# A change to a kernel

A Trainium2 kernel in raw Bass. Each change is traced through the code before it is run; then its result is given, and at the end why.

## The inputs

From the reference program:

~~~python
D_MODEL = 1024
BATCH = 1
SEQ = 512
DEPTH = 1
HG_HEADS = 4
HG_DIM = 128
HG_WIDTH = HG_HEADS * HG_DIM
HG_CHUNK = 64
AT_HEADS = 8
AT_KV_GROUPS = 2
AT_HEAD_DIM = 64
AT_WIDTH = AT_HEADS * AT_HEAD_DIM
AT_KV_WIDTH = AT_KV_GROUPS * AT_HEAD_DIM
Q_LORA = 256
IDX_HEADS = 8
IDX_DIM = 64
TOPK_MAX = 256
Q_BLOCK = 128
REL_BUCKETS = 32
REL_MAX_DIST = 128
D_FF = 4 * D_MODEL
EPS = 1e-6
IN_WIDTHS = (HG_WIDTH, HG_WIDTH, HG_WIDTH, HG_WIDTH,
             Q_LORA, AT_KV_WIDTH, AT_KV_WIDTH,
             IDX_DIM, IDX_HEADS,
             D_MODEL, D_MODEL)
IN_COLS = sum(IN_WIDTHS)
kernel_name = "hybrid_hgrn2_dsa_gated_block"
_drawn_inputs = setup_inputs
def setup_inputs(seed: int = 0) -> dict:
    key = jax.random.key(seed)
    ks = jax.random.split(key, 20)
    f32 = jnp.float32
    def w(k, shape, fan_in):
        return jax.random.normal(k, shape, f32) * (fan_in ** -0.5)
    def gain(k, shape):
        return 1.0 + 0.02 * jax.random.normal(k, shape, f32)
    return {
        "x": jax.random.normal(ks[0], (BATCH, SEQ, D_MODEL), f32),
        "attn_norm_g": gain(ks[1], (DEPTH, D_MODEL)),
        "w_in": w(ks[2], (DEPTH, D_MODEL, IN_COLS), D_MODEL),
        "hgrn_lb_logits": jax.random.normal(ks[3], (DEPTH + 1, HG_WIDTH), f32),
        "hgrn_norm_g": gain(ks[4], (DEPTH, HG_WIDTH)),
        "w_up_hgrn": w(ks[5], (DEPTH, HG_WIDTH, D_MODEL), HG_WIDTH),
        "q_norm_g": gain(ks[6], (DEPTH, Q_LORA)),
        "w_uq": w(ks[7], (DEPTH, Q_LORA, AT_WIDTH), Q_LORA),
        "w_iq": w(ks[8], (DEPTH, Q_LORA, IDX_HEADS * IDX_DIM), Q_LORA),
        "idx_k_norm_g": gain(ks[9], (DEPTH, IDX_DIM)),
        "idx_k_norm_b": 0.02 * jax.random.normal(ks[10], (DEPTH, IDX_DIM), f32),
        "rel_bias": 0.5 * jax.random.normal(ks[11], (REL_BUCKETS, AT_HEADS), f32),
        "w_up_attn": w(ks[12], (DEPTH, AT_WIDTH, D_MODEL), AT_WIDTH),
        "w_o": w(ks[13], (DEPTH, D_MODEL, D_MODEL), D_MODEL),
        "mlp_norm_g": gain(ks[14], (DEPTH, D_MODEL)),
        "w_mlp_in": w(ks[15], (DEPTH, D_MODEL, D_FF), D_MODEL),
        "w_mlp_out": w(ks[16], (DEPTH, D_FF, D_MODEL), D_FF),
        "final_norm_g": gain(ks[17], (D_MODEL,)),
    }
def setup_inputs(seed=0):
    import zlib
    import numpy as np
    out = dict(_drawn_inputs(seed))
    spreads = {}
    factors = {'hgrn_norm_g': 8.0,
     'q_norm_g': 6.429,
     'idx_k_norm_g': 6.682,
     'idx_k_norm_b': 7.197,
     'mlp_norm_g': 3.286,
     'final_norm_g': 2.863}
    for name, (base, spread) in spreads.items():
        noise = np.random.default_rng([zlib.crc32(name.encode()), seed]).standard_normal(out[name].shape)
        drawn = base * np.exp(spread * noise) if base else spread * noise
        out[name] = __import__('jax').numpy.asarray(drawn.astype(out[name].dtype))
    for name, factor in factors.items():
        out[name] = (out[name] * factor).astype(out[name].dtype)
    return out
~~~

## The kernel

This version passes the check below. Parts that the changes do not touch are left out, as marked.

~~~python
from contextlib import ExitStack
import numpy as np
import concourse.bass as bass
from concourse import mybir
F32 = mybir.dt.float32
F32R = mybir.dt.float32r
I32 = mybir.dt.int32
ALU = mybir.AluOpType
ACT = mybir.ActivationFunctionType
AX = mybir.AxisListType
P = 128
T = 512
D = 1024
NT = T // P
KD_ = D // P
HG = 4
# ... lines 17 to 19 left out
AH, DH = 8, 64
GR = 2
QL = 256
IH = 8
# ... lines 24 to 26 left out
EPS = 1e-6
# ... lines 28 to 30 left out
SLAB = 1024
SLOTS = 4
# ... lines 33 to 37 left out
NPLAN = len(PLAN)
FB = 512
NFB = F // FB
# ... lines 41 to 49 left out
TI = T - P
BT_LEN = P + WIN
def build(nc, x, slabs, vecs, consts, onehot, rel_bias, final_g, out):
    with ExitStack() as ctx:
        at = [0]
        base = 16512
        def place(name, off_kb, cols, dt=F32, rows=P):
# ... lines 57 to 60 left out
        whi = [place(f"whi{s}", 16 + 4 * s, SLAB, F32R) for s in range(SLOTS)]
        wlo = [place(f"wlo{s}", 32 + 4 * s, SLAB, F32R) for s in range(SLOTS)]
# ... lines 63 to 119 left out
        acc = {p: place(f"acc{p}", 104 + 4 * i, SLAB) for i, p in enumerate((2, 3, 6, 4, 5))}
        hf32 = place("hf32", 104, KD_ * T)
        d1 = place("d1", 145, SLAB)
# ... lines 123 to 128 left out
        fg = place("fg", 199.5, D)
# ... lines 130 to 143 left out
        mhalf = small[:, 216:220]
# ... lines 145 to 147 left out
        ssf, rsf = small[:, 234:238], small[:, 238:242]
        ssh = small[:, 255:256]
        ssg, r2y, nr2y = small[:, 242:246], small[:, 246:250], small[:, 0:4]
# ... lines 151 to 153 left out
        bank = [ctx.enter_context(nc.psum_tensor(f"bank{b}", [P, 512], F32)) for b in range(8)]
# ... lines 155 to 160 left out
        hi_done, lo_done, lod_done, slab_used = sem("hi_done"), sem("lo_done"), [sem(f"lod_done{q}") for q in range(SLOTS)], sem("slab_used")
        full = [sem(f"full{b}") for b in range(8)]
        free = [sem(f"free{b}") for b in range(8)]
        const_in, fg_in, y_in, out_done = sem("const_in"), sem("fg_in"), sem("y_in"), sem("out_done")
# ... lines 165 to 172 left out
        S = {n: sem(n) for n in names.split()}
        SQ_X, SQ_CQ, SQ_HG, SQ_Y, SQ_F = 0, NT, 2 * NT, 2 * NT + 4 * HG, 3 * NT + 4 * HG
# ... lines 175 to 319 left out
        MB2 = [uses[4 + t] + 1 for t in range(NT)]
        by_count, seen = {}, 0
        for n, (kind, j) in enumerate(PLAN):
# ... lines 323 to 326 left out
        BY_DMA = range(n_hg, n_gb + 6)
        NLO = NPLAN - len(BY_DMA) - 1
        def split_done(n):
# ... lines 330 to 333 left out
            return lo_done, n + 1 - sum(m in BY_DMA or m == 1 for m in range(n))
        def used_up(n):
# ... lines 336 to 338 left out
            return full[b], u + 1
        NST = NFB - 2
        WPB = 14
        W0 = 4 + 7
        def ring(j):
            return (NPLAN + j) % SLOTS
        UP_BANK = (3, 2, 3, 2, 3, 0, 3)
        PBANKS = ((4, 5), (6, 7), (0, 1), (2, 3), (0, 1), (2, 3), (0, 1))
        KEPT = (0, 1)
        USE_0 = [4, 4, 3, 3]
        USE_B = [4, 3, 4, 6]
        UP_OFF = (0, 0, 1, 1, 2, 0, 3)
# ... lines 351 to 357 stand in the diff
            return it * USE_B[b] + (MB + USE_0[b] + off)
        def up_use(q, it):
            return bank_use(UP_BANK[q], UP_OFF[q], it)
        def out_use(p, q, it):
            return bank_use(PBANKS[p][q], OUT_OFF[p, q], it)
        def product_full(p, q, it):
            b = PBANKS[p][q]
            return full[b], it + (MB2[b - 4] + 2) if p in KEPT else out_use(p, q, it) + 1
        def up_op(q, it):
            return it * WPB + (W0 + q + 1)
        def out_op(pos, it):
            at_ = pos if isinstance(it, int) and it < 0 else (1, 2, 3, 0, 4, 5, 6)[pos]
            return it * WPB + (W0 + 7 + at_ + 1)
        def last_op(k, it):
            return it * WPB + (W0 + 7 + k + 1)
        def raw_count(m, it):
            return it * 16 + 16 * ((NPLAN + m) // SLOTS + 2)
        def loop_blocks(eng, first, body, last):
            first()
            with eng.Fori(0, NST, 1) as it:
                body(it)
            last(NST)
# ... lines 380 to 384 left out
        def rows_hi(h):
            return slice(64 * (h % 2), 64 * (h % 2) + 64)
        def rows_lo(h):
            return slice(64 - 64 * (h % 2), 128 - 64 * (h % 2))
        def slab_view(t, s, kt):
            return t[s][:, :].rearrange("p (k c) -> p k c", k=kt)
# ... lines 391 to 425 left out
        hh3 = hh[:, :].rearrange("p (k t) -> p k t", k=4)
        hl3 = hl[:, :].rearrange("p (k t) -> p k t", k=4)
# ... lines 428 to 435 left out
        y3 = y[:, :].rearrange("p (t c) -> p t c", t=NT)
        ys3 = ys[:, :].rearrange("p (t c) -> p t c", t=NT)
# ... lines 438 to 452 left out
        out_t = out.rearrange("b (t p) d -> (b t) p d", p=P)
        block = ctx.enter_context(nc.Block())
        @block.sync
        def _(sp):
            for t in range(NT):
                if t == 2:
                    sp.dma_start(ident, consts[:, K_IDENT:K_IDENT + P]).then_inc(ident_in, 16)
                sp.dma_start(xs3[:, t, :], x_t[t]).then_inc(x_in[t], 16)
            sp.dma_start(vec[:, :], vecs).then_inc(vec_in, 16)
            def load(n):
                s = n % SLOTS
                if n >= SLOTS:
                    sp.wait_ge(*split_done(n - SLOTS))
                if n == SLOTS:
                    sp.wait_ge(S["lo1_done"], 1)
                sp.dma_start(raw[s][:, :], slabs[n]).then_inc(raw_in[s], 16)
# ... lines 469 to 473 left out
            def load_out(k, m, it):
                sp.dma_start(br[k][:, :], mlp_slab(m, it)).then_inc(br_in[k], 16)
# ... lines 476 to 479 left out
            def load_up(m, it):
                load_quarter(raw[ring(m)], m, it).then_inc(raw_in[ring(m)], 16)
            def load_sum(k, t, m, it):
                load_quarter(t, m, it).then_inc(sl_in[k], 16)
            def next_up(it):
                sp.wait_ge(lo_done, NLO + up_op(0, it))
                sp.wait_ge(us_in[3], it * 16 + 16)
                load_up(0, it + 1)
                sp.wait_ge(lo_done, NLO + up_op(1, it))
                sp.wait_ge(us_in[2], it * 16 + 16)
                load_sum(1, s1, 2, it + 1)
                sp.wait_ge(lo_done, NLO + up_op(2, it))
                sp.wait_ge(us_in[4], it * 16 + 16)
                load_sum(2, s2, 0, it + 1)
                sp.wait_ge(lo_done, NLO + up_op(3, it))
                load_sum(4, s4, 1, it + 1)
                sp.wait_ge(lo_done, NLO + up_op(4, it))
                load_up(2, it + 1)
                sp.wait_ge(lo_done, NLO + up_op(6, it))
                load_up(3, it + 1)
                load_up(1, it + 1)
            def next_out(it):
                sp.wait_ge(lo_done, NLO + out_op(2, it))
                load_out("11", 4, it + 1)
                sp.wait_ge(lo_done, NLO + out_op(5, it))
                load_out("22", 7, it + 1)
                sp.wait_ge(ds_in[4], it * 16 + 32)
                load_out("12", 6, it + 1)
                sp.wait_ge(lo_done, NLO + out_op(6, it))
# ... lines 509 to 511 left out
            sp.dma_start(cst[:, P:K_COLS], consts[:, P:K_COLS]).then_inc(const_in, 16)
            sp.dma_start(oneh[:, :], onehot).then_inc(const_in, 16)
            sp.dma_start(rb[:, :], rel_bias).then_inc(const_in, 16)
# ... lines 515 to 519 left out
            sp.wait_ge(full[b], u + 1)
            for k, m in (("12", 6), ("22", 7), ("11", 4), ("21", 5)):
                load_out(k, m, -1)
            for k, t, m in ((1, s1, 2), (2, s2, 0), (4, s4, 1)):
                load_sum(k, t, m, 0)
            for m in range(4):
                sp.wait_ge(lo_done, NLO + m + 1)
                load_up(m, 0)
            next_out(-1)
            with sp.Fori(0, NST, 1) as it:
                next_up(it)
# ... lines 531 to 543 stand in the diff
            pg = [0]
            def chain(ins):
                pg[0] += 1
                ins.then_inc(S["pool_step"], 1)
                pool.wait_ge(S["pool_step"], pg[0])
            def rsqrt_mean(dst, src, n, width):
                chain(pool.tensor_scalar(dst, src, 1.0 / width, EPS, ALU.mult, ALU.add))
                return pool.tensor_tensor(dst, dst, mhalf[:, 0:n], ALU.pow)
            chain(pool.memset(mhalf, -0.5))
            pool.memset(hA[:, :], 0.0).then_inc(S["a_zero"], 1)
            for t in range(NT):
                pool.wait_ge(S["sq_done"], SQ_X + t + 1)
                ss = ssx[:, t:t + 1]
                if t < NT - 1:
                    chain(pool.tensor_scalar(ss, ss, 1.0, EPS, ALU.mult, ALU.add))
                else:
                    pool.wait_ge(S["sqd_done"], 1)
                    chain(pool.tensor_tensor(ss, ss, ssx[:, NT:NT + 1], ALU.add))
                pool.tensor_tensor(rsx[:, t:t + 1], ss, mhalf[:, 0:1], ALU.pow).then_inc(S["rs_done"], 1)
            pool.wait_ge(lo_done, 1)
            pool.tensor_tensor(wlo[0][:, T:SLAB], raw[0][:, T:SLAB], whi[0][:, T:SLAB].bitcast(F32),
                               ALU.subtract).then_inc(S["lo1_done"], 1)
            pool.wait_ge(hi_done, 2)
            pool.tensor_tensor(wlo[1][:, :], raw[1][:, :], whi[1][:, :].bitcast(F32), ALU.subtract).then_inc(S["lo1_done"], 1)
            pool.wait_ge(lo_done, 2)
            chain(pool.memset(mskb[:, :], 1.0))
            for l in range(LEVELS):
                B, H = 2 << l, 1 << l
                m = mskb[:, 64 * l:64 * l + 64]
                chain(pool.affine_select(out=m, in_=m, compare_op=ALU.is_ge, fill=0.0, base=-H,
# ... lines 574 to 576 left out
            def do_side(s):
                if s[0] == "prep":
                    pool.wait_ge(S["sq_done"], SQ_CQ + NT)
# ... lines 580 to 593 left out
                if s[0] == "diff":
# ... lines 595 to 597 left out
                    if l >= 2:
                        b, u = BK["mul", l - 2][1]
                        pool.wait_ge(full[b], u + 1)
# ... lines 601 to 604 left out
                if s[0] == "out":
                    c = s[1]
                    pool.wait_ge(S["sq_done"], SQ_HG + HG * (c + 1))
                    rsqrt_mean(rso[:, 4 * c:4 * c + 4], sso[:, 4 * c:4 * c + 4], 4, P).then_inc(S["ro_done"], 1)
                if s[0] == "attn" and s[1] < NU:
                    u = s[1]
                    i, h = units[u]
                    if u == 0:
                        pool.wait_ge(S["bt_in"], 16)
                        b, n_ = BK["out", NT - 1][0]
                        pool.wait_ge(full[b], n_ + 1)
                    if h == 0:
                        pool.wait_ge(S["am_done"], i + 1)
                    if u >= 2:
                        b, n_ = BK["attn", u - 2][0]
                        pool.wait_ge(free[b], n_ + 1)
# ... lines 621 to 624 left out
                    pool.tensor_tensor(bm[u % 2][:, far:w], bt3[:, h, WIN - (w - far):WIN], sc_of(i)[:, far:w],
                                       ALU.add).then_inc(S["bm_done"], 1)
            def split_by_dma(n):
                if n in BY_DMA:
                    s = n % SLOTS
                    pool.wait_ge(S["neg_done"], n - BY_DMA[0] + 1)
                    pool.dma_start(wlo[s][:, :].bitcast(F32), raw[s][:, :], accum_op=ALU.add).then_inc(lod_done[s], 16)
# ... lines 632 to 635 left out
            for k in MLP_K:
                b, u = mlp_bank[k]
                pool.wait_ge(free[b], u + 1)
                pool.tensor_tensor(hf5[:, k // 4, :, k % 4, :], hTh3[:, k, :].bitcast(F32).rearrange("p (s t) -> p s t", s=2),
                                   hTl3[:, k, :].bitcast(F32).rearrange("p (s t) -> p s t", s=2),
                                   ALU.add).then_inc(S["tf_done"], 1)
            def add_into(to, of, signal):
                pool.dma_start(to[:, :], of[:, :], accum_op=ALU.add).then_inc(signal, 16)
            def sums(it):
# ... lines 645 to 647 left out
                pool.wait_ge(raw_in[ring(0)], raw_count(0, it + 1))
                pool.wait_ge(raw_in[ring(2)], raw_count(2, it + 1))
                add_into(r21, r11, us_in[3])
                pool.wait_ge(lo_done, NLO + out_op(order(it).index(0), it))
                add_into(br["12"], br["22"], ds_in[2])
                pool.wait_ge(sl_in[1], it * 16 + 32)
                pool.wait_ge(raw_in[ring(3)], raw_count(3, it + 1))
                add_into(s1, r22, us_in[1])
                pool.wait_ge(lo_done, NLO + out_op(3, it))
# ... lines 657 to 663 left out
                add_into(s4, s2, us_in[4])
            sums(-1)
            pool.wait_ge(S["sq_done"], SQ_Y + NT)
            chain(rsqrt_mean(rsy, ssy, NT, D))
            chain(pool.tensor_tensor(r2y, rsy, rsy, ALU.mult))
            pool.tensor_scalar(nr2y, r2y, -1.0, None, ALU.mult).then_inc(S["ry_done"], 1)
            for it in range(NST):
                sums(it)
            for q in range(2):
                pool.wait_ge(free[4 + q], MB2[q] + 1)
            add_into(acc[5], acc[2], S["mixa_in"])
# ... lines 675 to 692 stand in the diff
                s = n % SLOTS
                act.wait_ge(raw_in[s], 16 * (n // SLOTS + 1))
                if n >= SLOTS:
                    act.wait_ge(*used_up(n - SLOTS))
                act.copy(whi[s][:, :], raw[s][:, :]).then_inc(hi_done, 1)
            def neg(n):
                s = n % SLOTS
                if n in BY_DMA:
                    act.wait_ge(hi_done, n + 1)
                    act.activation(wlo[s][:, :], whi[s][:, :].bitcast(F32), ACT.Copy, scale=-1.0).then_inc(S["neg_done"], 1)
            def wait_full(bu):
                act.wait_ge(full[bu[0]], bu[1] + 1)
            squares = [0]
            def square(src, width, acc, scale=1.0):
                if squares[0]:
                    act.wait_ge(S["sq_done"], squares[0])
                squares[0] += 1
                act.activation((wide if width > T else junk)[:, 0:width], src, ACT.Square, scale=scale, accum_out=acc).then_inc(S["sq_done"], 1)
            for t in range(NT):
                act.wait_ge(x_in[t], 16)
                w = D if t < NT - 1 else D // 2
                square(xs3[:, t, 0:w], w, ssx[:, t:t + 1], D ** -0.5)
            hi(0)
            act.wait_ge(vec_in, 16)
            for k in range(KD_):
                act.wait_ge(full[k], 1)
                act.activation(hTh3[:, k, :], bank[k][:, :], ACT.Copy,
                               scale=vec[:, V_ATTN + k:V_ATTN + k + 1]).then_inc(S["hTh_done"], 1)
# ... lines 721 to 725 left out
            def copy_out(dst, bu, signal, **kw):
                wait_full(bu)
                act.activation(dst, bank[bu[0]][:, :], kw.pop("func", ACT.Copy), **kw).then_inc(S[signal], 1)
            def evict(n, p):
                kind, j = PLAN[n]
                last = p == PARTS - 1
                if kind == "c0" and j == 3:
                    b, u = tiles[n][p]
                    wait_full((b, u))
                    act.activation(c03[:, p, :], bank[b][:, :], ACT.Copy).then_inc(free[b], 1)
                    act.wait_ge(free[b], u + 1)
                    square(c03[:, p, 0:QL], QL, ssq[:, p:p + 1])
                if kind == "c1" and last:
                    b, u = c1_bank
                    wait_full(c1_bank)
                    act.activation(ikT[:, :], bank[b][0:DH + IH, :], ACT.Copy).then_inc(free[b], 1)
# ... lines 742 to 745 left out
                if kind in ("iq", "uq"):
                    dst, w, scale, signal = ((iqs_h, TI, 1.0, "iqh_done") if kind == "iq" else
# ... lines 748 to 752 left out
                    for h in (2 * p, 2 * p + 1):
                        act.activation(dst[h][rows_hi(h), :], bank[b][rows_hi(h), 0:w], ACT.Copy,
                                       scale=scale).then_inc(S[signal], 1)
                if kind == "hq" and last:
# ... lines 757 to 759 left out
                    act.activation(hQ[:, slot * T:(slot + 1) * T], bank[b][:, :], ACT.Copy).then_inc(free[b], 1)
                if kind == "hi" and j == 3:
                    b, u = tiles[n][p]
                    wait_full((b, u))
                    act.activation(hV3[:, p, :], bank[b][:, :], ACT.Copy).then_inc(free[b], 1)
                if kind == "hg" and j == 3:
# ... lines 766 to 769 left out
                    act.activation(hSG3[:, p, :], bank[b][:, :], ACT.Tanh, scale=0.5).then_inc(S["th_done"], 1)
                if kind == "ga" and last:
# ... lines 772 to 776 left out
                    act.activation(tha3[:, j, :], bank[b][:, :], ACT.Tanh, scale=0.5).then_inc(free[b], 1)
                if kind == "gb" and last:
                    b, u = tiles[n][0]
                    wait_full((b, u))
                    act.activation(thb3[:, j, :], bank[b][:, :], ACT.Tanh, scale=0.5).then_inc(free[b], 1)
# ... lines 782 to 788 left out
            def do_side(s):
# ... lines 790 to 807 left out
                if k == "index":
                    _, u, i, h = s
                    b, n_ = BK[s][0]
# ... lines 811 to 813 left out
                    act.activation(rel[u % 2][:, 0:W_of(i)], bank[b][:, 0:W_of(i)], ACT.Relu,
                                   scale=DH ** -0.5).then_inc(free[b], 1)
# ... lines 816 to 945 left out
            def up_full(q, it):
                act.wait_ge(full[UP_BANK[q]], up_use(q, it) + 1)
# ... lines 948 to 950 left out
            def quadrant(q, src, r, s, sign, it, n_):
# ... lines 952 to 955 left out
                else:
                    b = UP_BANK[q]
                    act.wait_ge(free[b], up_use(q, it) + 1)
                    act.activation(src[:, :], src[:, :], ACT.Relu, scale=sign).then_inc(S["relu_done"], 1)
                    act.wait_ge(S["relu_done"], it * 3 + n_)
                act.activation(a_part(s, r), two(src), ACT.Square).then_inc(S["hv_done"], 1)
            def relu(m):
                act.wait_ge(full[m], MB + 1)
# ... lines 964 to 989 left out
            def first_():
                act.wait_ge(full[7], MB2[3])
# ... lines 992 to 1017 left out
            def block_(it):
                up_part(it)
                up_full(3, it)
                hi_out(3, it)
                quadrant(3, rt[1], 0, 1, 1.0, it, 1)
                up_full(4, it)
# ... lines 1024 to 1029 left out
                up_full(6, it)
# ... lines 1031 to 1034 left out
            def last_(it):
                def w_hi(k):
                    act.wait_ge(br_in[w_last_in[k]], it * 16 + 32)
                    round_(ring(3 + k), w_last[k])
                def h_hi_(n_, r, s):
                    act.wait_ge(S["hv_done"], it * 4 + (4 + n_))
                    act.activation(hh3[:, 2 * r:2 * r + 2, 256 * s:256 * s + 256], a_part(s, r),
                                   ACT.Copy).then_inc(S["hh_done"], 1)
                up_part(it)
                quadrant(3, rt[1], 0, 1, 1.0, it, 1)
                h_hi_(1, 0, 1)
                w_hi(0)
                up_full(4, it)
                w_hi(1)
                quadrant(4, sb, 1, 1, -1.0, it, 2)
# ... lines 1050 to 1073 stand in the diff
                s = n % SLOTS
                dve.wait_ge(hi_done, n + 1)
                dve.tensor_tensor(wlo[s][:, :], raw[s][:, :], whi[s][:, :].bitcast(F32),
                                  ALU.subtract).then_inc(lo_done, 1)
            def wait_full(bu):
                dve.wait_ge(full[bu[0]], bu[1] + 1)
            def xn(t, of):
                dve.wait_ge(S["rs_done"], t + 1)
                dve.tensor_scalar(xs3[:, t, of], xs3[:, t, of], rsx[:, t:t + 1], None, ALU.mult).then_inc(S["xn_done"], 1)
            xn(0, slice(0, D))
            xn(1, slice(0, D))
            dve.wait_ge(x_in[3], 16)
            h_ = xs3[:, 3, D // 2:D]
            dve.tensor_tensor_reduce(rt[0][:, :], h_, h_, 1.0 / D, EPS, ALU.mult, ALU.add,
                                     ssx[:, NT:NT + 1]).then_inc(S["sqd_done"], 1)
            xn(2, slice(0, D))
            dve.wait_ge(S["sqd_done"], 1)
            xn(3, slice(0, D // 2))
            xn(3, slice(D // 2, D))
            dve.wait_ge(hi_done, 1)
            dve.tensor_tensor(wlo[0][:, 0:T], raw[0][:, 0:T], whi[0][:, 0:T].bitcast(F32), ALU.subtract).then_inc(lo_done, 1)
            dve.wait_ge(vec_in, 16)
            def lo_scaled(dst, bu, scale, hi_ap, hi_sem, val):
                dve.wait_ge(S[hi_sem], val)
                dve.scalar_tensor_tensor(out=dst, in0=bank[bu[0]][:, :], scalar=scale, in1=hi_ap.bitcast(F32),
                                         op0=ALU.mult, op1=ALU.subtract).then_inc(free[bu[0]], 1)
# ... lines 1100 to 1103 left out
            dve.tensor_scalar(ghg, vec[:, V_HG:V_HG + 4], 0.5, None, ALU.mult).then_inc(S["ghg_done"], 1)
            dve.wait_ge(S["lbs_done"], 1)
            dve.tensor_scalar(oml, lb, -1.0, 1.0, ALU.mult, ALU.add).then_inc(S["lb_done"], 1)
            lo(2)
            def evict(n, p):
                kind, j = PLAN[n]
                last = p == PARTS - 1
                if kind == "hf" and last:
# ... lines 1112 to 1115 left out
                    dve.tensor_scalar(f, f, oml[:, j:j + 1], lb[:, j:j + 1], ALU.mult, ALU.add).then_inc(S["f_done"], 1)
                    dve.wait_ge(S["f_done"], j + 1)
                    dve.tensor_scalar(k, f, -1.0, 1.0, ALU.mult, ALU.add).then_inc(S["k_done"], 1)
                if kind in ("iq", "uq"):
                    dst, w, scale, hi_sem = ((iqs_h, TI, 1.0, "iqh_done") if kind == "iq" else
# ... lines 1121 to 1123 left out
                    for h in (2 * p, 2 * p + 1):
                        ins = dve.scalar_tensor_tensor(out=dst[h][rows_lo(h), :], in0=bank[b][rows_hi(h), 0:w],
# ... lines 1126 to 1128 left out
                if kind == "hg" and j == 3:
                    b, u = tiles[n][p]
                    dve.wait_ge(S["th_done"], p + 1)
                    dve.scalar_tensor_tensor(out=hSG3[:, p, :], in0=hSG3[:, p, :], scalar=1.0, in1=bank[b][:, :],
                                             op0=ALU.add, op1=ALU.mult).then_inc(free[b], 1)
                if kind == "ua" and p % 2:
# ... lines 1135 to 1140 left out
                    dve.scalar_tensor_tensor(out=tha3[:, m, :], in0=tha3[:, m, :], scalar=1.0, in1=bank[b][:, :],
                                             op0=ALU.add, op1=ALU.mult).then_inc(free[b], 1)
                if kind == "ub" and p % 2:
# ... lines 1144 to 1149 left out
                    dve.scalar_tensor_tensor(out=thb3[:, m, :], in0=thb3[:, m, :], scalar=1.0, in1=bank[b][:, :],
                                             op0=ALU.add, op1=ALU.mult).then_inc(free[b], 1)
                if kind == "ub" and last:
                    for q, (b, u) in enumerate(tiles[n]):
                        m = 2 * j + q
                        dve.wait_ge(free[b], u + 1)
                        dve.tensor_tensor(tha3[:, m, :], tha3[:, m, :], thb3[:, m, :], ALU.add).then_inc(S["mix_done"], 1)
# ... lines 1157 to 1170 left out
            def do_side(s):
# ... lines 1172 to 1211 left out
                if k == "index":
                    _, u, i, h = s
                    b, n_ = BK[s][0]
# ... lines 1215 to 1309 left out
                if k == "use_k":
# ... lines 1311 to 1313 left out
                    dve.tensor_tensor(hK[:, :], hK[:, :], hX[1][:, :], ALU.mult).then_inc(S["kk_done"], 1)
                if k == "use_q":
                    dve.wait_ge(S["d0_done"], 1)
                    for to, of in ((slice(0, 2 * T), slice(2 * T, 4 * T)), (slice(2 * T, 4 * T), slice(0, 2 * T))):
                        ins = dve.tensor_tensor(hQ[:, to], hQ[:, to], hX[0][:, of], ALU.mult)
                    ins.then_inc(S["qd_done"], 1)
                if k == "state":
# ... lines 1321 to 1323 left out
                    for h in range(HG):
# ... lines 1325 to 1328 left out
                        else:
                            b, u = BK["out", c][0]
                            dve.wait_ge(full[b], u + 1)
                            dec = hx0_u[:, h * NT + c, C - 1:C]
                            ins = dve.scalar_tensor_tensor(out=st, in0=st, scalar=dec, in1=ps, op0=ALU.mult,
                                                           op1=ALU.add)
                    ins.then_inc(free[bs[0]], 1)
                if k == "on":
# ... lines 1337 to 1340 left out
                    for h in range(HG):
                        o = hO3[:, c, h * P:(h + 1) * P]
                        dve.scalar_tensor_tensor(out=o, in0=o, scalar=rso[:, 4 * c + h:4 * c + h + 1],
                                                 in1=hSG3[:, c, h * P:(h + 1) * P], op0=ALU.mult,
                                                 op1=ALU.mult).then_inc(S["on_done"], 1)
# ... lines 1346 to 1348 left out
                if k == "attn":
                    u = s[1]
                    bq, btp, bv = BK[s]
                    if u < NU:
# ... lines 1353 to 1358 left out
                        dve.tensor_tensor_reduce(tt[u % 3][:, 0:w], bank[bq[0]][:, 0:w], bm[u % 2][:, 0:w], -1.0,
                                                 3.4e38, ALU.add, ALU.min, nmx[:, u:u + 1]).then_inc(free[bq[0]], 1)
                    if bv is not None and units[u - 3][1] == AH - 1:
# ... lines 1362 to 1371 left out
                        dve.tensor_tensor(o_, o_, e_.unsqueeze(2).to_broadcast([P, AH, DH]),
                                          ALU.mult).then_inc(S["obn_done"], 1)
# ... lines 1374 to 1379 left out
            for n in range(NPLAN):
                first = [s for s in side[n] if s[0] in ("diff", "dput", "put") or s == ("xm", 0)]
                for s in first:
                    do_side(s)
                for p in range(PARTS):
                    if p == LO_PART[n] and n + AHEAD not in BY_DMA:
                        lo(n + AHEAD)
                    evict(n, p)
                    for s in woven[n][p]:
                        if s not in first:
                            do_side(s)
# ... lines 1391 to 1400 stand in the diff
                dve.wait_ge(hi_done, NPLAN + n_)
                dve.tensor_tensor(wlo[s][:, :], src[:, :], whi[s][:, :].bitcast(F32), ALU.subtract).then_inc(lo_done, 1)
            def lo_up(q, it):
                lo_op(up_op(q, it), ring(q), u_src[q])
            def lo_out(pos, it):
                lo_op(out_op(pos, it), ring(pos), w_src[order(it)[pos]])
            def w_sum(it):
                dve.wait_ge(br_in["12"], it * 16 + 32)
                dve.wait_ge(br_in["22"], it * 16 + 32)
                dve.tensor_tensor(d1[:, :], br["12"][:, :], br["22"][:, :], ALU.add).then_inc(S["wt_done"], 1)
            def s_sum(out_, a_, b_, op, it, hv_count=0, after=0):
# ... lines 1412 to 1416 left out
            def a_lo(pos, it):
# ... lines 1418 to 1420 left out
                if p in SIGN_OF:
                    dve.scalar_tensor_tensor(out=two(al[pos % 3]), in0=a_src[p], scalar=SIGN_OF[p], in1=hi_,
                                             op0=ALU.mult, op1=ALU.subtract).then_inc(S["al_done"], 1)
# ... lines 1424 to 1429 left out
            def t_rest(i):
                dve.wait_ge(S["thi_done"], i + 1)
                dve.scalar_tensor_tensor(out=t_lo[i], in0=t_src[i], scalar=T_SIGN[i], in1=t_hi[i].bitcast(F32),
                                         op0=ALU.mult, op1=ALU.subtract).then_inc(S["tlo_done"], 1)
            def gather(p, it):
                for q in range(2):
                    b = PBANKS[p][q]
                    dve.wait_ge(*product_full(p, q, it))
                    a_ = acc[p][:, q * T:(q + 1) * T]
# ... lines 1439 to 1442 left out
                    else:
                        dve.tensor_tensor(a_, bank[b][:, :], a_, ALU.add).then_inc(free[b], 1)
            def quadrant(q, kept, t, it):
                b = UP_BANK[q]
                dve.wait_ge(free[UP_BANK[kept]], up_use(kept, it) + 1)
                dve.wait_ge(full[b], up_use(q, it) + 1)
                dve.tensor_tensor(t[:, :], bank[b][:, :], t[:, :], ALU.add).then_inc(free[b], 1)
# ... lines 1450 to 1518 left out
            def add_quarter(t, c0, src):
                yy = y3[:, t, c0:c0 + 256]
                return dve.scalar_tensor_tensor(out=yy, in0=src[:, 0:256], scalar=r2y[:, t:t + 1], in1=yy, op0=ALU.mult,
                                                op1=ALU.add)
            def last_(it):
                def w_lo(k):
                    lo_op(last_op(k, it), ring(3 + k), w_last[k])
                def h_lo_(n_, r, s):
                    dve.wait_ge(S["hh_done"], n_)
                    at_ = (slice(None), slice(2 * r, 2 * r + 2), slice(256 * s, 256 * s + 256))
                    dve.tensor_tensor(hl3[at_], a_part(s, r), hh3[at_].bitcast(F32),
                                      ALU.subtract).then_inc(S["hl_done"], 1)
                def add_acc(r, half, t, scale, after):
                    if after:
                        dve.wait_ge(S["ymix_done"], after)
                    for q in range(2):
                        add_y(2 * r + q, half, t[:, q * T:(q + 1) * T], scale).then_inc(S["ymix_done"], 1)
                for q in range(2):
                    dve.wait_ge(free[q], out_use(6, q, NST - 1) + 1)
                    dve.wait_ge(free[2 + q], out_use(5, q, NST - 1) + 1)
                lo_up(3, it)
                dve.wait_ge(S["ry_done"], 1)
                for q in range(2):
                    dve.wait_ge(*product_full(1, q, NST - 1))
                    a_ = acc[5][:, q * T:(q + 1) * T]
                    dve.tensor_tensor(a_, bank[6 + q][:, :], a_, ALU.add).then_inc(S["mix_step"], 1)
# ... lines 1545 to 1547 left out
                for q in range(2):
                    dve.wait_ge(*product_full(0, q, NST - 1))
                    dve.tensor_tensor(d1[:, q * T:(q + 1) * T], bank[4 + q][:, :], acc[5][:, q * T:(q + 1) * T],
                                      ALU.add).then_inc(free[4 + q], 1)
                lo_up(5, it)
                lo_up(6, it)
                quadrant(3, 2, rt[1], it)
                for q in range(2):
                    dve.wait_ge(free[6 + q], MB2[2 + q] + 1)
                    dve.wait_ge(free[4 + q], MB2[q] + 1)
                add_acc(0, 0, acc[3], r2y, 0)
                quadrant(4, 1, sb, it)
                h_lo_(1, 0, 1)
                w_lo(0)
# ... lines 1562 to 1594 stand in the diff
        def _(pe):
            def wait_free(bu):
                if bu[1]:
                    pe.wait_ge(free[bu[0]], bu[1])
            def three(dst, lh, ll, rh, rl, start, stop):
                pe.matmul(dst, lh, rh, start=start, stop=False)
                pe.matmul(dst, lh, rl, start=False, stop=False)
                return pe.matmul(dst, ll, rh, start=False, stop=stop)
            def transposes(dst_bu, srcs):
                wait_free(dst_bu)
                for q, src in enumerate(srcs):
                    last = pe.transpose(bank[dst_bu[0]][:, q * P:(q + 1) * P], src, ident)
                last.then_inc(full[dst_bu[0]], 1)
            pe.wait_ge(ident_in, 16)
            for t in range(NT):
                pe.wait_ge(S["xn_done"], t + 1)
                for k in range(KD_):
# ... lines 1612 to 1614 left out
                    if t == NT - 1:
                        ins.then_inc(full[k], 1)
            def token_part(n, t, hi_, lo_, ts, k0, first, last):
                s = n % SLOTS
                wh, wl = slab_view(whi, s, 2), slab_view(wlo, s, 2)
                b, u = ts[t]
                for kk in range(2):
                    st, sp_ = first and kk == 0, last and kk == 1
                    if st:
                        wait_free((b, u))
                    k = k0 + kk
                    ins = three(bank[b][:, :], hi_[:, k, t * P:(t + 1) * P], lo_[:, k, t * P:(t + 1) * P],
                                wh[:, kk, :], wl[:, kk, :], st, sp_)
                if last:
                    ins.then_inc(full[b], 1)
                return ins
            def feature_part(bu, k0, hi_, lo_, wh, wl, kt, c0, split_of=None, t0=0, rounded=None):
# ... lines 1632 to 1643 left out
                if k0 + 2 == kt:
                    ins.then_inc(full[b], 1)
            def mms(n, p):
# ... lines 1647 to 1654 left out
                elif kind == "c1":
# ... lines 1656 to 1658 left out
                    wh = whi[s][:, 0:KD_ * (DH + IH)].rearrange("p (k c) -> p k c", k=KD_)
                    wl = wlo[s][:, 0:KD_ * (DH + IH)].rearrange("p (k c) -> p k c", k=KD_)
# ... lines 1661 to 1663 left out
                    if p == PARTS - 1:
                        ins.then_inc(full[b], 1)
# ... lines 1666 to 1685 left out
            def do_side(s):
# ... lines 1687 to 1711 left out
                if k == "index":
                    _, u, i, h = s
                    b, n_ = BK[s][0]
# ... lines 1715 to 1790 left out
                if k == "attn":
# ... lines 1792 to 1812 left out
                    if bv is not None:
# ... lines 1814 to 1826 left out
                        ins.then_inc(S["pv_done"] if v < NU - 1 else full[7], 1)
# ... lines 1828 to 1838 left out
            for t in range(NT):
                b, u = tiles[n_wo + 7][t]
                pe.wait_ge(free[b], u + 1)
                for k in MLP_K[0:5]:
                    ins = pe.transpose(bank[k][:, t * P:(t + 1) * P], y3[:, t, k * P:(k + 1) * P], ident)
                    if t == NT - 1:
                        ins.then_inc(full[k], 1)
            for k in MLP_K[5:8]:
                transposes(mlp_bank[k], [y3[:, t, k * P:(k + 1) * P] for t in range(NT)])
            def hidden(m):
                s = ring(m)
                wh, wl = slab_view(whi, s, KD_), slab_view(wlo, s, KD_)
                pe.wait_ge(lo_done, NLO + m + 1)
# ... lines 1852 to 1857 left out
                ins.then_inc(full[m], 1)
            def up_product(q, it):
                s, b = ring(q), UP_BANK[q]
                wh, wl = slab_view(whi, s, 8), slab_view(wlo, s, 8)
                pe.wait_ge(lo_done, NLO + up_op(q, it))
# ... lines 1863 to 1866 left out
                for m in range(2):
                    dst = bank[b][:, m * 256:(m + 1) * 256]
                    for k in range(4):
                        pe.matmul(dst, wh[:, 4 * m + k, :], h_hi[q][:, k, :], start=m + k == 0 and not onto, stop=False,
                                  skip_group_check=True)
                        pe.matmul(dst, wl[:, 4 * m + k, :], h_hi[q][:, k, :], start=False, stop=False, skip_group_check=True)
                        ins = pe.matmul(dst, wh[:, 4 * m + k, :], h_lo[q][:, k, :], start=False, stop=k == 3,
                                        skip_group_check=True)
                ins.then_inc(full[b], 1)
            def out_product(pos, it, begin, end):
                p, s = order(it)[pos], ring(pos)
                wh, wl = slab_view(whi, s, 2), slab_view(wlo, s, 2)
                kept = p in KEPT
                pe.wait_ge(lo_done, NLO + out_op(pos, it))
                pe.wait_ge(S["al_done"], it * 7 + (7 + pos + 1))
                for q in range(2):
# ... lines 1883 to 1885 left out
                    elif begin:
                        pe.wait_ge(free[b], MB2[b - 4])
                    for kk in range(2):
                        ins = three(bank[b][:, :], two(ah[pos % 3])[:, kk, q * P:(q + 1) * P],
                                    two(al[pos % 3])[:, kk, q * P:(q + 1) * P], wh[:, kk, :], wl[:, kk, :],
                                    (begin or not kept) and kk == 0, (end or not kept) and kk == 1)
                    ins.then_inc(full[b], 1)
            def block_(it, end=False):
                for q in range(7):
                    up_product(q, it)
                for pos in range(7):
                    out_product(pos, it, False, end)
# ... lines 1898 to 1930 stand in the diff
                out_product(pos, -1, True, False)
            with pe.Fori(0, NST - 1, 1) as it:
                block_(it)
            block_(NST - 1, end=True)
            last_(NST)
def constants():
    p = np.arange(P)
    k = np.zeros((P, K_COLS), np.float32)
    k[:, K_IDENT:K_IDENT + P] = np.eye(P)
    for l in range(LEVELS):
# ... lines 1941 to 1955 left out
def kernel(x, attn_norm_g, w_in, hgrn_lb_logits, hgrn_norm_g, w_up_hgrn, q_norm_g, w_uq, w_iq, idx_k_norm_g,
# ... lines 1957 to 1965 left out
    widths = (HGW, HGW, HGW, HGW, QL, GR * DH, GR * DH, DH, IH, D, D)
# ... lines 1967 to 1991 left out
    def cols(v):
# ... lines 1993 to 2006 left out
~~~

## The check

Each version is built for the chip and then run in the instruction-level simulator with its race detector on. The run must end, and the outputs must be finite and agree with the reference within bounds. A version can fail by a data race, a semaphore race, a deadlock, NaN or inf, wrong values, a read of memory that it has not written, or a refusal by the build. The simulator fills memory that was never written with NaN and refuses most reads of bytes that still belong to an earlier tile.

## Change 1, to the kernel above

~~~diff
--- before.py
+++ after.py
@@ -351,7 +351,7 @@
         OUT_OFF = {(2, 0): 1, (2, 1): 0, (4, 0): 2, (4, 1): 1, (6, 0): 3, (6, 1): 2,
                    (3, 0): 2, (3, 1): 4, (5, 0): 3, (5, 1): 5}
         LAST_OFF = (1, 0, 2, 4)
-        FIRST_HALF = (2, 3, 0, 1)
+        TILE_ORDER = (2, 3, 0, 1)
         def order(it):
             return (1, 2, 0, 3, 4, 5, 6) if isinstance(it, int) and it < 0 else tuple(range(7))
         def bank_use(b, off, it):
@@ -531,13 +531,14 @@
                 next_out(it)
             sp.wait_ge(lo_done, NLO + up_op(2, NST))
             sp.dma_start(fg[:, :], final_g.partition_broadcast(P)).then_inc(fg_in, 16)
-            for t in range(NT - 1):
-                sp.wait_ge(S["fin_done"], t + 1)
+            for i, t in enumerate(TILE_ORDER[:-1]):
+                sp.wait_ge(S["fin_done"], i + 1)
                 sp.dma_start(out_t[t], ys3[:, t, :]).then_inc(out_done, 16)
+            t = TILE_ORDER[-1]
             sp.wait_ge(S["act_fin"], 1)
-            sp.dma_start(out_t[NT - 1][:, 0:512], ys3[:, NT - 1, 0:512]).then_inc(out_done, 16)
+            sp.dma_start(out_t[t][:, 0:512], ys3[:, t, 0:512]).then_inc(out_done, 16)
             sp.wait_ge(S["fin_done"], NT)
-            sp.dma_start(out_t[NT - 1][:, 512:D], ys3[:, NT - 1, 512:D]).then_inc(out_done, 16)
+            sp.dma_start(out_t[t][:, 512:D], ys3[:, t, 512:D]).then_inc(out_done, 16)
             sp.wait_ge(out_done, 16 * (NT + 1))
         @block.gpsimd
         def _(pool):
@@ -675,18 +676,16 @@
             pool.wait_ge(S["mixa_in"], 16)
             add_into(acc[2], d1, S["mixb_in"])
             add_into(acc[6], acc[5], S["mixc_in"])
-            for n_, t in enumerate(FIRST_HALF):
-                pool.wait_ge(S["sq_done"], SQ_F + n_ + 1)
+            for i, t in enumerate(TILE_ORDER):
                 c = slice(t, t + 1)
-                pool.tensor_scalar(ssf[:, c], ssf[:, c], 1.0, EPS, ALU.mult, ALU.add).then_inc(S["fe_done"], 1)
-            pool.wait_ge(S["fe_done"], NT)
-            for t in range(NT + 1):
-                pool.wait_ge(S["sq_done"], SQ_F + NT + t + 1)
-                c = slice(min(t, NT - 1), min(t, NT - 1) + 1)
-                part = ssg[:, c] if t < NT else ssh
-                chain(pool.tensor_tensor(ssf[:, c], part, ssf[:, c], ALU.add))
-                if t != NT - 1:
-                    pool.tensor_tensor(rsf[:, c], ssf[:, c], mhalf[:, 0:1], ALU.pow).then_inc(S["rf_done"], 1)
+                pool.wait_ge(S["sq_done"], SQ_F + 2 * i + 1)
+                chain(pool.tensor_scalar(ssf[:, c], ssf[:, c], 1.0, EPS, ALU.mult, ALU.add))
+                pool.wait_ge(S["sq_done"], SQ_F + 2 * i + 2)
+                chain(pool.tensor_tensor(ssf[:, c], ssg[:, c], ssf[:, c], ALU.add))
+                if i == NT - 1:
+                    pool.wait_ge(S["sq_done"], SQ_F + 2 * i + 3)
+                    chain(pool.tensor_tensor(ssf[:, c], ssh, ssf[:, c], ALU.add))
+                pool.tensor_tensor(rsf[:, c], ssf[:, c], mhalf[:, 0:1], ALU.pow).then_inc(S["rf_done"], 1)
         @block.scalar
         def _(act):
             def hi(n):
@@ -1050,24 +1049,25 @@
                 h_hi_(2, 1, 1)
                 up_full(5, it)
                 w_hi(2)
+                w_hi(3)
                 quadrant(5, rt[0], 0, 0, 1.0, it, 3)
                 h_hi_(3, 0, 0)
                 quadrant(6, rt[1], 1, 0, -1.0, it, 0)
                 h_hi_(4, 1, 0)
-                w_hi(3)
             loop_blocks(act, first_, block_, last_)
-            for t in FIRST_HALF:
+            for i, t in enumerate(TILE_ORDER):
                 act.wait_ge(free[4 + t], MB2[t] + 2)
                 square(y3[:, t, 0:512], 512, ssf[:, t:t + 1], D ** -0.5)
-            for t in range(NT):
+                w = 512 if i < NT - 1 else 256
                 act.wait_ge(free[t], bank_use(t, LAST_OFF[t], NST) + 1)
-                w = 512 if t < NT - 1 else 256
                 square(y3[:, t, 512:512 + w], w, ssg[:, t:t + 1], D ** -0.5)
-            act.wait_ge(free[4], MB2[0] + 3)
-            square(y3[:, NT - 1, 768:D], 256, ssh, D ** -0.5)
+            b = 4 + TILE_ORDER[0]
+            act.wait_ge(free[b], MB2[TILE_ORDER[0]] + 3)
+            square(y3[:, TILE_ORDER[-1], 768:D], 256, ssh, D ** -0.5)
             act.wait_ge(S["rf_done"], NT)
             act.wait_ge(S["z_done"], 1)
-            act.activation(ys3[:, NT - 1, 0:512], z[:, :], ACT.Copy, scale=rsf[:, NT - 1:NT]).then_inc(S["act_fin"], 1)
+            c = slice(TILE_ORDER[-1], TILE_ORDER[-1] + 1)
+            act.activation(ys3[:, TILE_ORDER[-1], 0:512], z[:, :], ACT.Copy, scale=rsf[:, c]).then_inc(S["act_fin"], 1)
         @block.vector
         def _(dve):
             def lo(n):
@@ -1391,10 +1391,11 @@
             for q, k in enumerate(MLP_K):
                 lo_scaled(hTl3[:, k, :], mlp_bank[k], vec[:, V_MLP + k:V_MLP + k + 1], hTh3[:, k, :], "hTh_done",
                           KD_ + q + 1)
-            def final(t):
+            def final(i):
+                t = TILE_ORDER[i]
                 c = slice(t, t + 1)
-                dve.wait_ge(S["rf_done"], t + 1)
-                o = slice(512, D) if t == NT - 1 else slice(0, D)
+                dve.wait_ge(S["rf_done"], i + 1)
+                o = slice(512, D) if i == NT - 1 else slice(0, D)
                 dve.scalar_tensor_tensor(out=ys3[:, t, o], in0=y3[:, t, o], scalar=rsf[:, c], in1=fg[:, o],
                                          op0=ALU.mult, op1=ALU.mult).then_inc(S["fin_done"], 1)
             def lo_op(n_, s, src):
@@ -1562,33 +1563,35 @@
                 w_lo(1)
                 quadrant(5, 0, rt[0], it)
                 h_lo_(2, 1, 1)
-                add_acc(0, 1, d1, nr2y, 0)
+                w_lo(2)
+                w_lo(3)
                 h_lo_(3, 0, 0)
-                w_lo(2)
-                h_lo_(4, 1, 0)
-                w_lo(3)
                 dve.wait_ge(S["mixb_in"], 16)
                 add_acc(1, 1, acc[2], nr2y, 0)
+                h_lo_(4, 1, 0)
                 dve.wait_ge(S["mixc_in"], 16)
                 add_acc(1, 0, acc[6], r2y, 0)
-                add_acc(0, 1, acc[4], nr2y, 4)
-                dve.wait_ge(S["ymix_done"], 10)
-                for t in FIRST_HALF:
+                add_acc(0, 1, d1, nr2y, 0)
+                dve.wait_ge(S["ymix_done"], 8)
+                dve.wait_ge(fg_in, 16)
+                for i, t in enumerate(TILE_ORDER):
+                    if i == 1:
+                        add_acc(0, 1, acc[4], nr2y, 8)
+                        dve.wait_ge(S["ymix_done"], 10)
                     dve.wait_ge(full[4 + t], MB2[t] + NST + 2)
                     add_y(t, 0, bank[4 + t][:, :]).then_inc(free[4 + t], 1)
-                dve.wait_ge(fg_in, 16)
-                dve.wait_ge(free[4 + NT - 1], MB2[NT - 1] + 2)
-                dve.tensor_tensor(z[:, :], y3[:, NT - 1, 0:512], fg[:, 0:512], ALU.mult).then_inc(S["z_done"], 1)
-                for t in range(NT):
+                    if i:
+                        final(i - 1)
                     dve.wait_ge(full[t], bank_use(t, LAST_OFF[t], it) + 1)
-                    if t < NT - 1:
+                    if i < NT - 1:
                         add_y(t, 1, bank[t][:, :]).then_inc(free[t], 1)
                     else:
+                        dve.wait_ge(free[4 + t], MB2[t] + 2)
+                        dve.tensor_tensor(z[:, :], y3[:, t, 0:512], fg[:, 0:512], ALU.mult).then_inc(S["z_done"], 1)
                         add_quarter(t, 512, bank[t]).then_inc(free[t], 1)
-                        dve.wait_ge(full[4], MB2[0] + NST + 3)
-                        add_quarter(t, 768, bank[4]).then_inc(free[4], 1)
-                    if t:
-                        final(t - 1)
+                        b = 4 + TILE_ORDER[0]
+                        dve.wait_ge(full[b], MB2[TILE_ORDER[0]] + NST + 3)
+                        add_quarter(t, 768, bank[b]).then_inc(free[b], 1)
             loop_blocks(dve, first_, block_, last_)
             final(NT - 1)
         @block.tensor
@@ -1898,33 +1901,24 @@
             def last_(it):
                 for q in range(7):
                     up_product(q, it)
-                for ff, ts, n_ in ((0, (2, 3), 1), (1, (2, 3), 2), (0, (0, 1), 3), (1, (0, 1), 4)):
-                    s = ring(3 + ff)
-                    wh, wl = slab_view(whi, s, 2), slab_view(wlo, s, 2)
-                    pe.wait_ge(lo_done, NLO + last_op(ff, it))
-                    pe.wait_ge(S["hl_done"], n_)
-                    for t in ts:
-                        if ff == 0:
-                            pe.wait_ge(free[4 + t], MB2[t] + 1)
-                        for kk in range(2):
-                            k = 2 * ff + kk
-                            ins = three(bank[4 + t][:, :], hh3[:, k, t * P:(t + 1) * P], hl3[:, k, t * P:(t + 1) * P],
-                                        wh[:, kk, :], wl[:, kk, :], ff == 0 and kk == 0, k == 3)
-                        if ff == 1:
-                            ins.then_inc(full[4 + t], 1)
-                pe.wait_ge(lo_done, NLO + last_op(3, it))
-                pe.wait_ge(free[4], MB2[0] + 2)
-                for t in range(NT + 1):
-                    b, r = (t, t) if t < NT else (4, NT - 1)
-                    cols = slice(0, 512) if t < NT - 1 else slice(256 * (t - NT + 1), 256 * (t - NT + 2))
-                    if t < NT:
-                        pe.wait_ge(free[t], bank_use(t, LAST_OFF[t], it))
-                    for k in range(4):
-                        v = ring(5 + k // 2)
-                        wh, wl = slab_view(whi, v, 2), slab_view(wlo, v, 2)
-                        ins = three(bank[b][:, 0:cols.stop - cols.start], hh3[:, k, r * P:(r + 1) * P],
-                                    hl3[:, k, r * P:(r + 1) * P], wh[:, k % 2, cols], wl[:, k % 2, cols], k == 0, k == 3)
-                    ins.then_inc(full[b], 1)
+                pe.wait_ge(lo_done, NLO + last_op(1, it))
+                for i, t in enumerate(TILE_ORDER):
+                    pe.wait_ge(S["hl_done"], 2 if i < 2 else 4)
+                    pe.wait_ge(free[4 + t], MB2[t] + 1)
+                    pe.wait_ge(free[t], bank_use(t, LAST_OFF[t], it))
+                    pieces = [(4 + t, 3, slice(0, 512)), (t, 5, slice(0, 512))]
+                    if i == NT - 1:
+                        pe.wait_ge(free[4 + TILE_ORDER[0]], MB2[TILE_ORDER[0]] + 2)
+                        pieces = [pieces[0], (t, 5, slice(0, 256)), (4 + TILE_ORDER[0], 5, slice(256, 512))]
+                    for n_, (b, w0, cols) in enumerate(pieces):
+                        if i == 0 and n_ == 1:
+                            pe.wait_ge(lo_done, NLO + last_op(3, it))
+                        for k in range(4):
+                            v = ring(w0 + k // 2)
+                            wh, wl = slab_view(whi, v, 2), slab_view(wlo, v, 2)
+                            ins = three(bank[b][:, 0:cols.stop - cols.start], hh3[:, k, t * P:(t + 1) * P],
+                                        hl3[:, k, t * P:(t + 1) * P], wh[:, k % 2, cols], wl[:, k % 2, cols], k == 0, k == 3)
+                        ins.then_inc(full[b], 1)
             for m in range(4):
                 hidden(m)
             for pos in range(7):
~~~

### Trace

Step 1. Hunks in order.
- H1: FIRST_HALF is renamed TILE_ORDER = (2, 3, 0, 1).
- H2 (sync): output stores follow TILE_ORDER; fin_done, act_fin, out_done, ys3.
- H3 (gpsimd): ssf, ssg, ssh and rsf are handled per tile; sq_done, rf_done. fe_done disappears.
- H4 (scalar): w_hi(3) moves from after quadrant(6) to right after w_hi(2). Squares are paired per tile; the final ACT copy uses tile 1.
- H5 (vector): final(i) maps to TILE_ORDER[i].
- H6 (vector): w_lo(2) and w_lo(3) move before h_lo_(3); the add_acc calls are reordered. The tile loop interleaves both halves, and the last quarter goes to bank 6.
- H7 (tensor): last_ runs both halves per tile; banks 0-7, slots ring(3) to ring(6).

Step 2. Stores. At i = 0, 1, 2 sync waits fin_done 1, 2, 3 and stores tiles 2, 3, 0. DVE runs final(0), final(1), final(2) in that order, each incrementing once. Tile 1 goes out as two halves, after act_fin 1 and fin_done 4. That makes five stores, and the last wait is 16 * 5. The order agrees.

Step 3. Pool counts. ACT squares for index i give sq_done SQ_F + 2i + 1 and SQ_F + 2i + 2, and the extra one gives SQ_F + 9. Pool waits for 2i + 1, then 2i + 2, and at i = 3 for 2i + 3 = 9. Do the read-modify-writes of ssf[:, c] follow each other with no wait? `chain` puts a pool_step wait after each, and the pow carries rf_done. The fe_done wait that was removed is replaced by the chain. All operands are small SBUF slices, which GpSimd may access.

Step 4. ymix_done in H6. add_acc(0,0) gives 2, (1,1) gives 4, (1,0) gives 6, and (0,1) with d1 gives 8. The wait for 8 precedes tiles 2 and 3. At i = 1, acc[4] is added with after = 8, giving 10, then a wait for 10, before tiles 0 and 1 are touched at i = 2 and 3. d1 is written with free[4 + q] increments, and the waits `free[4 + q], MB2[q] + 1` stand before. The DMA into acc[2] only reads d1, so reading it here does not conflict. The mixb_in and mixc_in waits still precede acc[2] and acc[6].

Step 5. PSUM handshake in H7.
- i = 0: PE writes bank 6 after free[6] >= MB2[2] + 1, then bank 2 after its own free. DVE waits full[6] >= MB2[2] + NST + 2, adds, and raises free[6] to MB2[2] + 2.
- i = 1 and i = 2 use banks 7, 3 and 4, 0.
- i = 3: PE uses bank 5, then bank 1 columns 0:256, then bank 6 again after free[6] >= MB2[2] + 2. DVE waits full[6] >= MB2[2] + NST + 3. ACT waits free[6] >= MB2[2] + 3 before the ssh square.
Each group starts with k == 0 in a bank already emptied. The hidden-activation parts wanted are also right: tiles 2 and 3 are columns 256:512, which h_lo_(1) and h_lo_(2) supply (hl_done 2); tiles 0 and 1 need 4.

Step 6. Could final(i - 1) on DVE block the loop? final(0) waits rf_done 1, which needs ACT's squares of tile 2. Those need free[6] and free[2], both raised by DVE at i = 0. The same holds for i = 2 and 3, and z_done is raised before final(3). No cycle. fg_in is awaited before the loop, ahead of every final.

Step 7. Weight slots. `round_(ring(3 + k), w_last[k])` gives k = 0 ring(3), k = 1 ring(4), k = 2 ring(5), k = 3 ring(6). These are the slots the last up products read: `s, b = ring(q), UP_BANK[q]` with `wh, wl = slab_view(whi, s, 8), slab_view(wlo, s, 8)`. So overwriting whi[ring(6)] requires up_product(6) to have finished. ring(6) equals ring(2), so product 2 used the slot as well, but the later reader is 6.

Step 8. What guards each overwrite on ACT? w_hi(1) follows `up_full(4, it)` and w_hi(2) follows `up_full(5, it)`. Formerly w_hi(3) followed quadrant(6), which consumes product 6. After H4 the sequence is up_full(5), w_hi(2), w_hi(3), quadrant(5), h_hi_(3), quadrant(6). up_full(5) waits full[0]; product 6 signals full[3]. PE issues `for q in range(7): up_product(q, it)`, so product 5 being full says nothing of product 6, which PE runs next. The body of quadrant(6) is left out, but it now comes after the write in any case.

Step 9. Can another wait in w_hi(3) order it? It has `act.wait_ge(br_in[w_last_in[k]], it * 16 + 32)`. That counts arrival of a DMA issued by sync in next_out(NST - 1), whose printed waits are on lo_done of out_op values and on ds_in in the previous trip. None of these follows up_product(6, NST). The round_ body is not printed; its arguments are only a slot and a source, and w_hi(0) to w_hi(2) need their up_full calls outside it. The block_ body shows the same discipline: `up_full(3, it)` then `hi_out(3, it)`.

Step 10. Timing. After full[0] rises for product 5, PE runs product 6: 2 * 4 * 3 = 24 matmuls of 256 columns reading whi[ring(6)] and wlo[ring(6)]. ACT needs only w_hi(2), one 1024-column pass near 1 µs, before it writes whi[ring(6)]. Even at one column per 2.4 GHz cycle, 24 * 256 columns take about 2.6 µs, so the overlap is likely as well as unordered. The Trainium skill's overview says the engines run in parallel and synchronize only through semaphores.

Step 11. The same on DVE. w_lo(3) is lo_op(last_op(3), ring(6), ...), which writes wlo[ring(6)] after waiting for hi_done of w_hi(3). Before it DVE has quadrant(5, 0, rt[0]), which waits full[0] for product 5, and h_lo_(2), which waits hh_done 2. Before the change w_lo(3) came after h_lo_(4), whose hh_done 4 follows ACT's quadrant(6). That cover is gone, so wlo[ring(6)] has the same conflict with product 6's reads.

Step 12. Ranking. The tile reorder, counts and PSUM reuse hold. The moved w_hi(3) and w_lo(3) leave writes of slot ring(6) unordered against PE reads in up_product(6, NST). Overwritten weights could also give wrong values, but the race detector should meet the unordered access first. The forecast is a data race on whi at ring(6).

Verdict before the run: it fails with a data race (chance of passing: 6 in 100).

### Result

The version failed with a data race.

~~~text
RaceCondition: Single-core race (core 0)
WRITE(whi1_54) without proper synchronization with prior op READ(whi1_54) which is PE instruction #3684, but this WRITE is only synchronized with PE instructions through #3681.
Prior Instruction I-6579 :  PE Matmult out=[dt.float32@bank3_set:[[512, 128], [1, 256]]] in=[dt.float32r@hTl_62_set+256:[[4096, 128], [1, 256]], dt.float32r@whi1_54_set:[[1024, 128], [1, 128]]] start_tensor_calc=False stop_tensor_calc=False tile_size=(128, 128) tile_position=(0, 0) 
Current Instruction I-1888 : ACT TensorCopy wait:S[br_in22]>=128 out=[dt.float32r@whi1_54_set:[[1024, 128], [1, 1024]]] in=[dt.float32@br22_126_set:[[1024, 128], [1, 1024]]]  update:S[hi_done]++1
~~~

## Trying a fix

Step 8 already found this fault. The ACT TensorCopy waits on br_in22 for 128, the 6 * 16 + 32 of `w_hi` if NST is 6. Its whi1_54 is then ring(6). PE #3684 is the third matmul of product 6 on bank3, and the order stops at #3681, product 5.

~~~diff
--- before.py
+++ after.py
@@ -1050,4 +1050,5 @@
                 up_full(5, it)
                 w_hi(2)
+                up_full(6, it)
                 w_hi(3)
                 quadrant(5, rt[0], 0, 0, 1.0, it, 3)
~~~

`up_full(6, it)` holds `w_hi(3)` until product 6 has read its slot, and `w_lo(3)` inherits the order through hi_done. A deadlock is unlikely: the message shows product 6 running although ACT had not reached quadrant(5). The count is the one that `block_` uses. The main risk is a second fault in what this one hid: the earlier `final` writes into ys, whose placement is left out, or the new order of the tiles. Chance of passing: 80 in 100.

The patched version passed the check.

The run confirms that `up_full(6, it)` before `w_hi(3)` ends the reported race and shows no deadlock and no fault in the new tile order; the patched version was not run on a chip. The patch cures the fault and keeps the early `w_hi(3)`. It gives up an overlap: `quadrant(5, ...)` and `h_hi_(3, 0, 0)` on ACT now also stand behind product 6. Placing `up_full(6, it)` and `w_hi(3)` directly before `quadrant(6, ...)` would free them. The lists `w_last` and `w_last_in` are left out, so that the reported copy is `w_hi(3)` is inferred from the message and borne out by the pass.

## Why change 1 failed

The deciding rule is in the code and the message: an engine's write into a slot must be ordered by semaphores after the slot's last reader when that reader is on another engine. Before the change `w_hi(3)` stood after `quadrant(6, ...)`, whose waiting lines are left out, and `w_lo(3)` after `h_lo_(4, 1, 0)`. A chip could be harmed too, since the Trainium skill's architecture overview says that engines run in parallel unless a semaphore orders them, so product 6 could multiply by the weights that came from `br["22"]`.

The trace in hindsight. Steps 8 and 9 decided it: the wait on `full[0]` reaches only through product 5, and `br_in` counts only arrival. One side remark in step 9 does not match the printed lines: `w_hi(0)` has no `up_full` call before it in the printed lines of `last_`; it stands after `up_part(it)`, `quadrant(3, ...)` and `h_hi_(1, 0, 1)`. The forecast does not rest on that remark.

Step 9 left the body of `round_` open, and step 8 that of `quadrant(6)`. The message settles the first: the write carries only the wait on arrival and stays unordered with product 6. The `wlo[ring(6)]` conflict of step 11 was not reported. The patched version does not have it, because `w_lo(3)` waits for the `hi_done` of a `w_hi(3)` that now follows `up_full(6, it)`.

To carry over. When a refill of a shared weight slot is moved earlier, find the slot's last reader and check that a wait that covers that reader's completion, directly or through another engine, still precedes the write; a wait for an earlier product does not serve, nor does the arrival of new data whose load did not itself wait for that reader. Check the low-part write on the other engine too.
